# A change to a kernel

A Trainium2 kernel in raw Bass. Each change is traced through the code before it is run; then its result is given, and at the end why.

## The inputs

From the reference program:

~~~python
D_MODEL = 1024
BATCH = 1
SEQ = 256
DEPTH = 1
CONV_DIM = 512
CONV_WIDTH = 3
N_HEADS = 16
N_KV_HEADS = 4
HEAD_DIM = 64
GROUP = N_HEADS // N_KV_HEADS
CMP_LEN = 32
CMP_STRIDE = 16
CMP_HIDDEN = 256
SEL_LEN = 64
SEL_TOP = 16
WINDOW = 512
Q_BLOCK = 64
N_NSA_BRANCHES = 3
D_FF = -(-8 * D_MODEL // (3 * 256)) * 256
EPS = 1e-6
Q_COLS = N_HEADS * HEAD_DIM
KV_COLS = N_KV_HEADS * HEAD_DIM
IN_SIZES = (CONV_DIM, CONV_DIM, CONV_DIM, Q_COLS,
            KV_COLS, KV_COLS, KV_COLS, KV_COLS, KV_COLS, KV_COLS,
            N_NSA_BRANCHES * N_HEADS, D_MODEL, D_MODEL)
IN_COLS = sum(IN_SIZES)
MIX_WIDTH = D_MODEL
DA_HEADS = 4
DA_QK_DIM = 64
DA_V_DIM = 2 * DA_QK_DIM
DA_WIDTH = DA_HEADS * DA_V_DIM
GLA_HEADS = 4
GLA_V_DIM = 64
GLA_K_DIM = GLA_V_DIM // 2
GLA_WIDTH = GLA_HEADS * GLA_V_DIM
GLA_GATE_RANK = 16
GLA_GATE_NORM = 16.0
GLA_CHUNK = 64
POOL_WINDOWS = (2, 4, 8, 16)
POOL_GROUPS = 4
POOL_WIDTH = MIX_WIDTH - DA_WIDTH - GLA_WIDTH
DA_V_COLS = DA_WIDTH
def setup_inputs(seed=0):
    out = dict(first_inputs(seed))
    for name, value in second_inputs(seed + 1).items():
        if name != "x":
            out[name + "_2"] = value
    return out
def setup_inputs(seed=0):
    import zlib
    import numpy as np
    out = dict(_drawn_inputs(seed))
    spreads = {}
    factors = {'cmp_pos_k': 21.53, 'lambda_vecs_2': 4.532, 'gla_gate_b_2': 5.755}
    for name, (base, spread) in spreads.items():
        noise = np.random.default_rng([zlib.crc32(name.encode()), seed]).standard_normal(out[name].shape)
        drawn = base * np.exp(spread * noise) if base else spread * noise
        out[name] = jnp.asarray(drawn.astype(out[name].dtype))
    for name, factor in factors.items():
        out[name] = (out[name] * factor).astype(out[name].dtype)
    return out
~~~

## The kernel

This version passes the check below. Parts that the changes do not touch are left out, as marked.

~~~python
import math
import numpy as np
from contextlib import ExitStack
import concourse.bass as bass
from concourse import mybir
F32 = mybir.dt.float32
F32R = mybir.dt.float32r
I32 = mybir.dt.int32
BF16 = mybir.dt.bfloat16
ALU = mybir.AluOpType
ACT = mybir.ActivationFunctionType
AX = mybir.AxisListType
S = 256
# ... lines 14 to 16 left out
SLOT = 2048
NRAW, NSPL = 4, 3
NCH = 20
# ... lines 20 to 23 left out
        self.e, self.sem, self.n = e, sem, 0
# ... lines 25 to 32 left out
    def take(self, n, sem, value):
        if n in self.until:
            self.e.wait_ge(*self.until[n])
        self.until[n] = (sem, value)
def flatten(v):
    return v.rearrange("p a b -> p (a b)")
def halves(h):
    return slice(512 * h, 512 * h + 512)
def program(nc, A, out):
    with ExitStack() as ctx:
        def sb(name, shape, dt=F32):
            return ctx.enter_context(nc.sbuf_tensor(name, shape, dt))
        def sem(name):
            return ctx.enter_context(nc.semaphore("s_" + name))
# ... lines 47 to 49 left out
        AA = sb("AA", [128, NCH, 2, S], F32R)
        RAW = [sb(f"RAW{i}", [128, SLOT]) for i in range(NRAW)]
        HI = [sb(f"HI{i}", [128, SLOT], F32R) for i in range(NSPL)]
        LO = [sb(f"LO{i}", [128, SLOT], F32R) for i in range(NSPL)]
        QT = sb("QT", [128, 2, 4, S])
# ... lines 55 to 57 left out
        PT = sb("PT", [128, 2, 512])
# ... lines 59 to 62 left out
        TMP = sb("TMP", [128, 2, 512])
        ident = sb("ident", [128, 128])
# ... lines 65 to 70 left out
        W2K = sb("W2K", [128, 2, 128])
        W2V = sb("W2V", [128, 2, 64])
        HT = sb("HT", [128, 2, 2, 60])
        KC = sb("KC", [128, 2, 64])
        GATE = sb("GATE", [128, 2, 3, 16])
# ... lines 76 to 78 left out
        CST = sb("CST", [128, 512])
        OH = sb("OH", [33, 384])
        REL = sb("REL", [33, 4])
# ... lines 82 to 96 stand in the diff
        SCALED2 = [flatten(v[:, :, :]) for v in (PR, TMP)]
        SCRAP2 = flatten(PT[:, :, :])
        QK = flatten(SGC[:, :, :]).rearrange("p (t n) -> p t n", t=2)
        V2 = flatten(SGA[:, 0:4, :]).rearrange("p (t n) -> p t n", t=2)
        GQ, GK, LR, ONES = QT[:, 1, 0, :], QT[:, 1, 1, :], QT[:, 1, 2, :], QT[:, 1, 3, :]
# ... lines 102 to 114 left out
        POOLED = [CG[:, 1, :], flatten(LV[:, :, :])]
        MX = 8
        POOL_STEPS = 16
        x_in = [sem(f"x_in{i}") for i in range(4)]
        unit0_in, row_in = sem("unit0_in"), sem("row_in")
# ... lines 120 to 126 stand in the diff
        gate_sb = sem("gate_sb")
        gain2, final_x, normal_x, pool_step = sem("gain2"), sem("final_x"), sem("normal_x"), sem("pool_step")
        states0, scan_ones, lr_act = sem("states0"), sem("scan_ones"), sem("lr_act")
# ... lines 130 to 133 left out
        turn_pe, turn_hi, turn_lo = sem("turn_pe"), sem("turn_hi"), sem("turn_lo")
        keys_pe, keys_sb = sem("keys_pe"), sem("keys_sb")
# ... lines 136 to 145 stand in the diff
        weight_sb, pturn_pe, pturn_sb, o_pe = sem("weight_sb"), sem("pturn_pe"), sem("pturn_sb"), sem("o_pe")
        cg_pe, cg_sb, up_pe, up_sb, bg_pe, bg_sb = (sem(n) for n in ("cg_pe", "cg_sb", "up_pe", "up_sb", "bg_pe", "bg_sb"))
# ... lines 148 to 156 left out
        tm_pe, tm_sb, fm_pe, fm_sb = sem("tm_pe"), sem("tm_sb"), sem("fm_pe"), sem("fm_sb")
# ... lines 158 to 160 left out
        z_pe, z_mul, z_dve, z_act, soft_act = (sem(n) for n in ("z_pe", "z_mul", "z_dve", "z_act", "soft_act"))
# ... lines 162 to 169 left out
        units = []
        def cols(w, c0, n, done, value):
            units.append((w.rearrange("(t p) n -> p t n", p=128)[:, :, c0:c0 + n], w.shape[0] // 128, n, done, value))
        def wrows(w, k0, done, value):
            units.append((w.rearrange("(t p) n -> p t n", p=128)[:, k0:k0 + 2, :], 2, w.shape[1], done, value))
        def ffn_units(g, u, d, ff0, acc0):
            for lo, hi in ((0, 6), (6, 11)):
                for i in range(lo, hi):
                    cols(g, 256 * i, 256, fg_pe, ff0 + 2 * i + 2)
                    cols(u, 256 * i, 256, fu_pe, ff0 + 2 * i + 2)
                for i in range(lo, hi):
                    wrows(d, 2 * i, acc_pe, acc0 + (42 if i == 9 else 4 * i + 4))
        w1 = A["w_in"][0]
        QO, KO, GBO = 1536, 2560, 4096
        cols(w1, KO + 512, 256, keys_pe, 2)
# ... lines 185 to 198 stand in the diff
        for i in range(2):
            for o, done in ((512, cg_pe), (1024, up_pe), (0, bg_pe)):
                cols(w1, o + 256 * i, 256, done, 2 * i + 2)
        for i in range(4):
            cols(w1, GBO + 48 + 256 * i, 256, gate_pe, 2 * i + 2)
# ... lines 204 to 207 left out
        for i in range(4):
            cols(A["w_attn_out"][0], 256 * i, 256, mix_pe, 2 * i + 2)
        for i in range(4):
            wrows(A["w_o"][0], 2 * i, acc_pe, (4, 8, 14, 16)[i])
        ffn_units(A["w_gate"][0], A["w_up"][0], A["w_down"][0], 0, 16)
        w2in = A["w_in_2"][0]
# ... lines 214 to 220 stand in the diff
        cols(w2in, 2320, 256, tm_pe, 14)
        cols(w2in, 1280, 256, tm_pe, 16)
        cols(w2in, 2064, 256, tm_pe, 18)
        for i, value in ((3, 64), (0, 68), (1, 74), (2, 76)):
            wrows(A["w_out_2"][0], 2 * i, acc_pe, value)
        ffn_units(A["w_gate_2"][0], A["w_up_2"][0], A["w_down_2"][0], 22, 76)
        landed, total = [], [0] * NRAW
# ... lines 228 to 234 stand in the diff
        steps, ends = [], []
        for t in range(2):
            for c in range(2):
                steps += in_round(c, t, 0) + ([(None, 0, t, 0)] if c == 0 else []) + in_round(c, t, 1)
                ends.append(len(steps) - 1)
        NSTEP = len(steps)
        CMP = [s for s in range(NSTEP) if steps[s][0] is None]
        SCORE, OB = [B[2], B[3], B[4]], B[7]
        begins, score_no = [], []
        for s in range(NSTEP):
            if steps[s][0] is None or steps[s][1] % 2 == 0:
                begins.append(s)
            score_no.append(len(begins))
        FILL_AT = [2 if i % 4 == 0 else 1 for i in range(NSTEP + 2)]
# ... lines 249 to 256 stand in the diff
                return ring[i % size][:, :].rearrange("p (t j h d) -> p t j h d", h=2, j=2, d=64)[:, :, k, :, :]
            return ring[i % size][:, k * nk * n // 2:(k + 1) * nk * n // 2]
# ... lines 259 to 270 left out
        def _(e):
            for h in range(2):
                e.dma_start(X[:, 0, halves(h)], A["x"][0, 0:128, halves(h)]).then_inc(x_in[h], 16)
                if h == 0:
                    e.dma_start(GAIN[0:128:64, :], A["g_mix"][0, :].rearrange("(a n) -> a n", a=2)).then_inc(row_in, 16)
            for i, (src, nk, n, _, _) in enumerate(units):
                if i >= NRAW:
                    e.wait_ge(split_lo, 2 * (i - NRAW) + 2)
                dst = RAW[i % NRAW][:, 0:nk * n].rearrange("p (t n) -> p t n", t=nk)
                if i == 0:
                    e.dma_start(dst[:, 0:4, :], src[:, 0:4, :]).then_inc(unit0_in, 16)
                    e.dma_start(dst[:, 4:8, :], src[:, 4:8, :]).then_inc(raw_in[0], 16)
                    for h in range(2):
                        e.wait_ge(x_in[2 + h], 16)
                elif len(src.shape) == 4:
                    for h in range(2):
                        e.dma_start(dst[:, :, 128 * h:128 * h + 128], src[:, :, h, :]).then_inc(raw_in[i % NRAW], 16)
                else:
                    e.dma_start(dst, src).then_inc(raw_in[i % NRAW], 16)
# ... lines 290 to 295 left out
        def _(e):
            def gain(i, src):
                e.dma_start(GB[:, i, :], src.partition_broadcast(128)).then_inc(gain_in[i], 16)
            e.memset(ones[:, :], 1.0).then_inc(setup, 1)
            e.memset(ident[:, :], 0.0).then_inc(setup, 1)
# ... lines 301 to 304 left out
            def root(n, dst, src, k=2):
                e.wait_ge(mean_sb, n)
                e.tensor_tensor(dst, src, ROOT[:, 0:k], ALU.pow).then_inc(root_sb, 1)
            e.dma_start(VR[0:12, :], A["conv_w"][0].rearrange("k (c p) -> (k c) p", p=128)).then_inc(rows_in, 16)
            e.dma_start(VR[12:28, :], A["cmp_pos_k"][0].rearrange("(l a) d -> l (a d)", a=2)).then_inc(rows_in, 16)
            e.dma_start(VR[28:44, :], A["cmp_pos_v"][0].rearrange("(l a) d -> l (a d)", a=2)).then_inc(rows_in, 16)
            e.dma_start(VR[44:46, :], A["pool_scale_2"][0, :].rearrange("(c p) -> c p", p=128)).then_inc(rows_in, 16)
            e.dma_start(VR[46:47, :], A["gla_gate_b_2"]).then_inc(rows_in, 16)
            e.wait_ge(setup, HALF)
            root(1, ST[:, 6:8], ST[:, 4:6])
            for i, n in ((47, "q_norm_g_2"), (48, "k_norm_g_2"), (50, "gla_norm_g_2")):
                for a in range(2):
                    e.dma_start(VR[i:i + 1, 64 * a:64 * a + 64], A[n]).then_inc(rows_in, 16)
            e.dma_start(VR[49:50, :], A["da_subln_g_2"]).then_inc(rows_in, 16)
# ... lines 319 to 325 left out
                            pattern=[[-1, 128]], channel_multiplier=1).then_inc(setup, 1)
            e.memset(maskc[:, :, :], 0.0).then_inc(setup, 1)
            e.wait_ge(setup, 9)
# ... lines 329 to 334 stand in the diff
                e.dma_start(W2K[:, :, 64 * c:64 * c + 64], A["cmp_w2_k"][0].rearrange("(t p) n -> p t n", p=128)).then_inc(first_in, 16)
            e.dma_start(W2V[:, :, :], A["cmp_w2_v"][0].rearrange("(t p) n -> p t n", p=128)).then_inc(first_in, 16)
# ... lines 337 to 341 left out
            e.dma_start(OH[:, :], A["c_onehot"]).then_inc(first_in, 16)
            e.dma_start(REL[0:32, :], A["rel_bias_2"]).then_inc(first_in, 16)
            e.wait_ge(setup, GMASK)
# ... lines 345 to 351 stand in the diff
            e.wait_ge(setup, FAR)
            e.memset(hmask[:, :], 0.0).then_inc(setup, 1)
# ... lines 354 to 360 left out
            def gates(dst, first):
                for ch in range(8):
                    e.wait_ge(gate_tanh, first + ch + 1)
                    e.tensor_scalar(dst[:, ch, :], dst[:, ch, :], 0.5, 0.5, ALU.mult, ALU.add).then_inc(gate_sb, 1)
# ... lines 365 to 431 left out
        def _(e):
            own = Own(e, act_step)
            for h in range(2):
                e.dma_start(X[:, 1, halves(h)], A["x"][0, 128:256, halves(h)]).then_inc(x_in[2 + h], 16)
            def hi(i, k=None):
                for k in (0, 1) if k is None else (k,):
                    if i == 0 and k == 0:
                        e.wait_ge(unit0_in, 16)
                    elif k == 0 or i == 0:
                        e.wait_ge(raw_in[i % NRAW], landed[i])
                        if i >= NSPL:
                            e.wait_ge(units[i - NSPL][3], units[i - NSPL][4])
                    e.activation(pieces(HI, NSPL, i, k), pieces(RAW, NRAW, i, k), ACT.Copy).then_inc(split_hi, 1)
            def turned(n, bank, c0, t):
                e.wait_ge(turn_pe, n + 1 - 4 * (n >= 8))
                e.activation(AH[:, c0:c0 + 4, t * 128:t * 128 + 128], bank[:, :].rearrange("p (c q) -> p c q", c=4),
                             ACT.Copy).then_inc(turn_hi, 1)
# ... lines 449 to 457 left out
            for h in range(2):
                e.wait_ge(gained_sb, 2 + h)
                e.activation(TOK[:, 1, halves(h)], TOK[:, 1, halves(h)], ACT.Copy, scale=ST[:, 7:8]).then_inc(scaled_act, 1)
# ... lines 461 to 467 left out
            def keys(br, c):
                e.wait_ge(keys_pe, 2 * br + c + 1)
                e.activation(KT[:, br, c, :], B[c][:, 0:S], ACT.Copy).then_inc(keys_sb, 1)
            def values(br, t):
                e.wait_ge(vals_pe, 2 * br + t + 1)
                e.activation(VV[:, br, t, :], B[t][:, 0:256], ACT.Copy).then_inc(vals_sb, 1)
            keys(0, 0)
            hi(2, 0)
            keys(0, 1)
            hi(2, 1)
# ... lines 478 to 530 stand in the diff
                k, q = s % 2, s % 3
                e.wait_ge(most_sb, s + 1)
                if s >= 2:
# ... lines 534 to 544 left out
            def turned_weights(s):
                e.wait_ge(pturn_pe, s + 1)
                dst = PT[:, s % 2, :]
                if s in CMP:
                    dst = TMP[:, steps[s][2], :]
                elif s >= 2:
                    e.wait_ge(o_pe, s - 1)
                e.activation(dst, B[5 + s % 2][:, :], ACT.Copy).then_inc(pturn_sb, 1)
            def taken(n):
                e.wait_ge(o_pe, ends[n] + 1)
                d = slice(n // 2 * 128, n // 2 * 128 + 128)
                e.activation(AH[:, 12 + 4 * (n % 2):16 + 4 * (n % 2), d], OB[:, :].rearrange("p (c q) -> p c q", c=4),
                             ACT.Copy).then_inc(turn_hi, 1)
            def gates(dst, u, first):
                for i in range(4):
                    hi(u + i + 2)
                    for c in range(2):
                        ch = 2 * i + c
                        e.wait_ge(gate_pe, first + ch + 1)
                        e.activation(dst[:, ch, :], B[c][:, 0:S], ACT.Tanh, scale=0.5).then_inc(gate_tanh, 1)
# ... lines 565 to 685 left out
            def token_major(n, bank, dst, t):
                e.wait_ge(tm_pe, n)
                e.activation(dst, bank[:, 0:256], ACT.Copy, scale=ST[:, 28 + t:29 + t]).then_inc(tm_sb, 1)
            def qk_squares(part):
                for t in range(2):
                    e.wait_ge(tm_sb, 4 * part + 3 + t)
                    c = halves(part)
                    e.activation(SCALED2[t][:, c], QK[:, t, c], ACT.Square, scale=0.125).then_inc(qk_sq, 1)
            def qk_turned(part, dst, col):
                for t in range(2):
                    e.wait_ge(qkturn_pe, 2 * part + t + 1)
                    e.activation(dst[:, :, t * 128:t * 128 + 128], B[5 + t][:, :].rearrange("p (h q) -> p h q", h=4),
                                 ACT.Copy, scale=VT[:, col:col + 1]).then_inc(qkturn_sb, 1)
# ... lines 699 to 708 left out
            hi(U_TWO + 4)
            qk(2, (4, 1))
            spread(2)
            hi(U_TWO + 5)
# ... lines 713 to 719 stand in the diff
            hi(U_TWO + 6, 1)
            hi(U_TWO + 7)
# ... lines 722 to 729 left out
            def decays():
                e.wait_ge(scan_dve, 1)
                e.activation(E1, BB, ACT.Exp, scale=1.0 / 16).then_inc(decay_act, 1)
                e.activation(E2, BB, ACT.Exp, scale=-1.0 / 16).then_inc(decay_act, 1)
                e.wait_ge(scan_dve, 2)
                for c in range(4):
                    e.activation(KE[:, 64 * c:64 * c + 64], BB[:, 64 * c:64 * c + 64], ACT.Exp, bias=ST[:, 16 + c:17 + c],
                                 scale=-1.0 / 16).then_inc(decay_act, 1)
# ... lines 738 to 748 left out
            def second_turned(i):
# ... lines 750 to 752 left out
                e.activation(PT[:, i % 2, :], B[(5, 5, 6)[i]][:, :], ACT.Copy).then_inc(d_turn_sb, 1)
# ... lines 754 to 759 left out
            def mixed(n, pe, src, dst, col):
# ... lines 761 to 763 left out
                e.activation(dst, src, ACT.Copy, scale=VT[:, col:col + 1]).then_inc(mturn_hi, 1)
# ... lines 765 to 818 left out
        def _(e):
            own = Own(e, dve_step)
            def lo(i, k=None):
                for k in (0, 1) if k is None else (k,):
                    e.wait_ge(split_hi, 2 * i + k + 1)
                    e.tensor_tensor(pieces(LO, NSPL, i, k), pieces(RAW, NRAW, i, k), pieces(HI, NSPL, i, k),
                                    ALU.subtract).then_inc(split_lo, 1)
            def turned(n, bank, c0, t):
                e.wait_ge(turn_hi, n + 1)
                d = slice(t * 128, t * 128 + 128)
                e.tensor_tensor(AL[:, c0:c0 + 4, d], bank[:, :].rearrange("p (c q) -> p c q", c=4), AH[:, c0:c0 + 4, d],
                                ALU.subtract).then_inc(turn_lo, 1)
            def rsqrt(dst, ms, n):
# ... lines 832 to 834 left out
                for i in range(3):
# ... lines 836 to 840 left out
                    last = e.scalar_tensor_tensor(dst if i == 2 else y, t, 1.5, y, ALU.add, ALU.mult)
# ... lines 842 to 849 left out
            e.scalar_tensor_tensor(ST[:, 4:6], ST[:, 0:4:2], EPS, ST[:, 1:4:2], ALU.add, ALU.add).then_inc(mean_sb, 1)
# ... lines 851 to 865 left out
            def block_sums(kv, src, c):
# ... lines 867 to 870 left out
                for half in range(2):
                    for par in range(2):
                        s0 = B[c][half * 64:half * 64 + 64, par:S]
                        i0 = bass.AP(s0.tensor, s0.offset, [list(s0.ap[0]), [2, 16], [16, 15]])
                        pos = VT[par * 64:par * 64 + 64, 12 + 16 * kv:28 + 16 * kv]
                        x = e.tensor_tensor(xv[par * 64:par * 64 + 64, :, 2 * c + half, :], i0,
                                            pos.unsqueeze(2).to_broadcast([64, 16, 15]), ALU.add)
# ... lines 878 to 885 stand in the diff
            block_low(0, SGC)
            lo(3, 1)
            block_sums(1, SGA, 0)
            lo(4)
            block_sums(1, SGA, 1)
# ... lines 891 to 912 stand in the diff
                k, q = s % 2, s % 3
                br, g, t, h0 = steps[s]
                e.wait_ge(score_pe, score_no[s])
                if br is None:
# ... lines 917 to 921 left out
                    for c in range(2):
                        dst, src = compressed_scores(SCORE[q], pr, c)
# ... lines 924 to 930 left out
                    e.tensor_tensor(pr, pr, nm.unsqueeze(2).to_broadcast([128, 16, 32]), ALU.subtract).then_inc(most_sb, 1)
# ... lines 932 to 935 left out
            def weights(s):
# ... lines 937 to 939 left out
                gate = GATE[:, t, 0, :] if br is None else GATE[:, t, 1 + br, 4 * g + h0:4 * g + h0 + n]
# ... lines 941 to 953 left out
            def taken(n):
                e.wait_ge(turn_hi, 5 + n)
                d, c = slice(n // 2 * 128, n // 2 * 128 + 128), 12 + 4 * (n % 2)
                e.tensor_tensor(AL[:, c:c + 4, d], OB[:, :].rearrange("p (c q) -> p c q", c=4), AH[:, c:c + 4, d],
                                ALU.subtract).then_inc(turn_lo, 1)
# ... lines 959 to 1127 left out
            def feature_major(n, bank, dst, p=128, scale=1.0):
                e.wait_ge(fm_pe, n)
                e.scalar_tensor_tensor(dst, bank[0:p, 0:S], scale, RR[0:p, :], ALU.mult, ALU.mult).then_inc(fm_sb, 1)
# ... lines 1131 to 1284 left out
        def _(e):
            take = Banks(e).take
            def unit_ready(i, k):
                e.wait_ge(split_lo, 2 * i + k + 1)
            def chunks(nk, part):
                return range(nk) if part is None else range(part * nk // 2, (part + 1) * nk // 2)
            def stationary(i, c0, dst, ch, new, when=None, n=128):
                hi, lo, nk = view(HI, i), view(LO, i), units[i][1]
                heads = len(units[i][0].shape) == 4
                for t in range(nk):
                    if heads and t == 0:
                        unit_ready(i, c0 // 128)
                    elif new and t == 0:
                        unit_ready(i, 0 if when else 1)
                    elif new and when and t == nk // 2:
                        unit_ready(i, 1)
                    if when and t % (nk // 2) == 0:
                        e.wait_ge(when[0], when[1 + 2 * t // nk])
                    ah, al = AH[:, ch + t, :], AL[:, ch + t, :]
                    for k, (w, a) in enumerate(((hi, ah), (hi, al), (lo, ah))):
                        x = e.matmul(dst, w[:, t, c0:c0 + n], a, start=(t == 0 and k == 0),
                                     stop=(t == nk - 1 and k == 2))
                return x
            def both(i, c0, dst, ch, new, when=None, part=None):
                hi, lo, nk = view(HI, i), view(LO, i), units[i][1]
# ... lines 1310 to 1325 left out
            def moving(i, c0, n, dst, ch, tt, new, first=True, last=True, when=None, part=None):
                hi, lo, nk = view(HI, i), view(LO, i), units[i][1]
# ... lines 1328 to 1362 left out
            def keys(i, br, c):
                take(c, keys_sb, 2 * br + c + 1)
                stationary(i, 128 * c, B[c][:, 0:S], 0, c == 0).then_inc(keys_pe, 1)
            def values(i, br, t):
                take(t, vals_sb, 2 * br + t + 1)
                moving(i, 0, 256, B[t][:, 0:256], 0, t, t == 0).then_inc(vals_pe, 1)
# ... lines 1369 to 1393 left out
            e.transpose(B[5][:, 0:51], VR[0:51, :], ident[0:51, 0:51]).then_inc(rows_pe, 1)
            for kv in range(2):
# ... lines 1396 to 1446 stand in the diff
            def scores(s):
                br, g, t, h0 = steps[s]
                if br is None:
# ... lines 1450 to 1478 left out
            def outputs(s):
                k = s % 2
                br, g, t, h0 = steps[s]
                first, last = s == 0 or s - 1 in ends, s in ends
# ... lines 1483 to 1497 left out
                blocks = PT[:, k, :].rearrange("p (b a q) -> p a b q", a=2, q=128)
                for kb in range(t + 1):
                    for odd in range(2):
                        r = slice(64 * odd, 64 * odd + 64)
                        v = VV[:, br, kb, 64 * g:64 * g + 64]
                        if t == 0:
                            o, w = 256 * (g % 2), blocks[:, odd]
                            dst = OB[r, o:o + 256].rearrange("p (b q) -> p b q", b=2)
                        else:
                            o, w = 256 * (g % 2) + 64 * h0, PT[:, k, 256 * odd + 128 * kb:256 * odd + 128 * kb + 128]
                            dst = OB[r, o:o + 128]
# ... lines 1509 to 1600 left out
            def ffn(first, f0, resid0, n, nspread, targets, turns, begin):
                for i in range(11):
                    g, u = ffn_unit(first, "gate", i), ffn_unit(first, "up", i)
                    for c in range(2):
                        if i == 0:
                            both(g, 128 * c, B[c], 0, c == 0, (turn_lo, n + 2, n + 4) if c == 0 else None,
                                 part=1).then_inc(fg_pe, 1)
# ... lines 1608 to 1624 left out
            def spread(n, bank):
                e.wait_ge(diag_sb, 2 * n)
                take(bank, spread_sb, n)
                e.matmul(B[bank][:, 0:S], ones[:, :], PT[:, 0, 0:S], start=True, stop=True).then_inc(spread_pe, 1)
# ... lines 1629 to 1632 left out
            def qk_begun(t):
                take((1, 0)[t], tm_sb, t + 1)
                moving(U_TWO, 0, 256, B[(1, 0)[t]][:, 0:256], 0, t, t == 0, when=(turn_lo, 14, 16) if t == 0 else None, part=0)
            last_pair(U_WO + 2, acc_banks, 4, mix_lo, (6, 8), [TOK[:, t, :] for t in range(2)], 8, gate_begun(U_FF1, 0, 8))
            ffn(U_FF1, 0, 4, 8, 1, SCALED2, 12, qk_begun)
            def token_major(i, n, banks):
                for t in range(2):
# ... lines 1640 to 1649 stand in the diff
                w = 128 * (t + 1)
                for m in range(2):
# ... lines 1652 to 1658 left out
            def second_turn(i):
                bank = (5, 5, 6)[i]
# ... lines 1661 to 1665 left out
            def second_outputs(i):
                t, h0, n = SECOND[i]
                w, bank = 128 * (t + 1), (7, 4)[t]
# ... lines 1669 to 1684 left out
            for t in range(2):
                moving(U_TWO, 0, 256, B[(1, 0)[t]][:, 0:256], 0, t, t == 0, when=(turn_lo, 14, 16) if t == 0 else None,
                       part=1).then_inc(tm_pe, 1)
# ... lines 1688 to 1691 left out
            def qk_turn(part):
                for t in range(2):
                    e.wait_ge(qkn_sb, 2 * part + t + 1)
                    take(5 + t, qkturn_sb, 2 * part + t + 1)
                    for h in range(4):
                        o = 512 * part + 128 * h
# ... lines 1698 to 1709 stand in the diff
            second_scores(0)
            token_major(U_TWO + 6, 9, (0, 1))
            second_scores(1)
            token_major(U_TWO + 7, 11, (7, 4))
# ... lines 1714 to 1838 left out
~~~

## The check

Each version is built for the chip and then run in the instruction-level simulator with its race detector on. The run must end, and the outputs must be finite and agree with the reference within bounds. A version can fail by a data race, a semaphore race, a deadlock, NaN or inf, wrong values, a read of memory that it has not written, or a refusal by the build. The simulator fills memory that was never written with NaN and refuses most reads of bytes that still belong to an earlier tile.

## Change 1, to the kernel above

~~~diff
--- before.py
+++ after.py
@@ -82,15 +82,15 @@
         ones = sb("ones", [128, 128])
         RR = sb("RR", [128, S])
         LV = sb("LV", [128, 4, 64])
-        GW = sb("GW", [16, 128])
+        GW = sb("GW", [80, 128])
         PW = sb("PW", [128, 2, 64])
         ROOT = sb("ROOT", [128, 8])
         hmask = sb("hmask", [128, 256])
         B = [ctx.enter_context(nc.psum_tensor(f"B{i}", [128, 512], F32)) for i in range(8)]
         bias_rows = nc.dram_tensor("bias_rows", (4, 128, ROW), F32, kind="Internal").ap()
         AH, AL = AA[:, :, 0, :], AA[:, :, 1, :]
-        BLOCKS = [AA[:, 12 + 4 * kv:16 + 4 * kv, :, :].rearrange("p c a n -> p (c a n)").rearrange("p (a n) -> p a n", a=2)
-                  for kv in range(2)]
+        BLOCKS = [AA[:, 12 + 4 * kv:16 + 4 * kv, :, :].rearrange("p c a n -> p (c a n)")
+                  .rearrange("p (l a n) -> p l a n", a=2, n=64) for kv in range(2)]
         VB = SGA[:, 4:8, :]
         BI = QT[:, 0, :, :].rearrange("p a b -> p (a b)").rearrange("p (h k) -> p h k", h=4)
         G2 = flatten(SGA[:, 0:4, :])
@@ -120,7 +120,7 @@
         raw_in = [sem(f"raw_in{i}") for i in range(NRAW)]
         gain_in = [sem("gain0_in"), sem("gain1_in")]
         rows_in, first_in, second_in = sem("rows_in"), sem("first_in"), sem("second_in")
-        FIRST_IN, SECOND_IN = 80, 48
+        FIRST_IN, SECOND_IN = 80, 64
         bias_moved, out_done = sem("bias_moved"), sem("out_done")
         setup = sem("setup")
         ONE, IDENT, HALF, IDENTB, MASKF, MASKC, KC0, VB0, UP0, GMASK, FAR, HMASK = 1, 3, 4, 6, 8, 10, 11, 12, 13, 16, 17, 22
@@ -136,10 +136,10 @@
         vals_pe, vals_sb = sem("vals_pe"), sem("vals_sb")
         rows_pe, rows_sb = sem("rows_pe"), sem("rows_sb")
         block_pe, block_sb, block_hi, block_lo = sem("block_pe"), sem("block_sb"), sem("block_hi"), sem("block_lo")
-        gates_pe, gates_tanh, gturn_pe, gates_sb = sem("gates_pe"), sem("gates_tanh"), sem("gturn_pe"), sem("gates_sb")
+        gates_pe, gates_act, gturn_pe, gates_sb = sem("gates_pe"), sem("gates_act"), sem("gturn_pe"), sem("gates_sb")
         q_pe, q_sb = sem("q_pe"), sem("q_sb")
         hid_pe, hid_act, hid_dve = sem("hid_pe"), sem("hid_act"), sem("hid_dve")
-        hturn_pe, hturn_sb = sem("hturn_pe"), sem("hturn_sb")
+        hturn_pe, pads = sem("hturn_pe"), sem("pads")
         ck_pe, ck_sb, cv_pe, cv_sb = sem("ck_pe"), sem("ck_sb"), sem("cv_pe"), sem("cv_sb")
         rel_pe, rel_sb = sem("rel_pe"), sem("rel_sb")
         score_pe, masked_sb, most_sb, exp_sb = sem("score_pe"), sem("masked_sb"), sem("most_sb"), sem("exp_sb")
@@ -185,14 +185,16 @@
         cols(w1, KO, 256, block_pe, 2)
         cols(w1, KO + 256, 256, block_pe, 4)
         cols(w1, GBO, 48, gates_pe, 1)
+        U_Q, U_HID = (4, 7, 10, 11), (5, 8)
         for u in range(4):
             c, jj = u // 2, u % 2
             units.append((w1.rearrange("(t p) n -> p t n", p=128)[:, :, QO + 512 * c:QO + 512 * c + 512]
                           .rearrange("p t (h j) -> p t h j", h=2)[:, :, :, 128 * jj:128 * jj + 128], 8, 256, q_pe, 2 * u + 2))
-        for kv, n in enumerate(("cmp_w1_k", "cmp_w1_v")):
-            for i in range(2):
-                units.append((A[n][0].rearrange("(t p) n -> p t n", p=128)[:, 8 * i:8 * i + 8, :], 8, 256,
-                              hid_pe, 2 * kv + i + 1))
+            if u < 2:
+                n = ("cmp_w1_k", "cmp_w1_v")[u]
+                for i in range(2):
+                    units.append((A[n][0].rearrange("(t p) n -> p t n", p=128)[:, 8 * i:8 * i + 8, :], 8, 256, hid_pe,
+                                  2 * u + i + 1))
         cols(w1, KO + 768, 256, vals_pe, 2)
         cols(w1, KO + 1024, 256, keys_pe, 4)
         cols(w1, KO + 1280, 256, vals_pe, 4)
@@ -214,7 +216,7 @@
         for i, o in enumerate((0, 256, 512)):
             cols(w2in, o, 256, tm_pe, 2 * i + 2)
         cols(w2in, 768, 256, tm_pe, 8)
-        cols(w2in, 2048, 128, fm_pe, 1)
+        cols(w2in, 2048, 16, fm_pe, 1)
         cols(w2in, 1536, 256, fm_pe, 3)
         cols(w2in, 1792, 256, tm_pe, 10)
         cols(w2in, 1024, 256, tm_pe, 12)
@@ -228,7 +230,7 @@
         for i, unit in enumerate(units):
             total[i % NRAW] += 32 if len(unit[0].shape) == 4 else 16
             landed.append(total[i % NRAW])
-        U_KEYS, U_BLOCK, U_GATES, U_Q, U_HID, U_VALS = 0, 1, 3, 4, 8, 12
+        U_KEYS, U_BLOCK, U_GATES, U_VALS = 0, 1, 3, 12
         U_FILL, U_MIX, U_WO, U_FF1, U_TWO, U_OUT, U_FF2 = 13, 31, 35, 39, 72, 83, 87
         def in_round(c, t, br):
             return [(br, 2 * c + half, t, h0) for h0 in range(0, 4, 4 // (t + 1)) for half in range(2)]
@@ -249,8 +251,14 @@
         def view(ring, i):
             _, nk, n, _, _ = units[i]
             return ring[i % NSPL][:, 0:nk * n].rearrange("p (t n) -> p t n", t=nk)
+        def beside(i):
+            return HI[i % NSPL][:, 0:1024].rearrange("p (t a n) -> p t a n", a=2, n=64)
         def pieces(ring, size, i, k):
             src, nk, n, _, _ = units[i]
+            if n < 64:
+                if ring is RAW:
+                    return ring[i % size][:, 0:nk * n].rearrange("p (t n) -> p t n", t=nk)[:, 4 * k:4 * k + 4, :]
+                return beside(i)[:, 4 * k:4 * k + 4, (0 if ring is HI else 1), 0:n]
             if len(src.shape) == 4:
                 if ring is RAW:
                     return ring[i % size][:, :].rearrange("p (t h j d) -> p t j h d", h=2, j=2, d=64)[:, :, k, :, :]
@@ -329,6 +337,8 @@
             e.affine_select(out=maskc[:, :, :], in_=maskc[:, :, :], compare_op=ALU.is_ge, fill=NEG, base=-31,
                             pattern=[[128, 2], [-16, 32]], channel_multiplier=1).then_inc(setup, 1)
             e.memset(KC[:, :, :], 0.0).then_inc(setup, 1)
+            for kv in range(2):
+                e.memset(BLOCKS[kv][:, :, 0, 60:64].bitcast(F32), 0.0).then_inc(pads, 1)
             e.memset(VB, 0.0).then_inc(setup, 1)
             e.memset(UP[:, :, 0:2], 0.0).then_inc(setup, 1)
             for c in range(2):
@@ -345,7 +355,8 @@
             e.memset(REL[32:33, :], NEG).then_inc(setup, 1)
             e.dma_start(LV[:, :, :], A["lambda_vecs_2"][0].rearrange("a d -> (a d)").partition_broadcast(128)
                         .rearrange("p (a d) -> p a d", a=4)).then_inc(second_in, 16)
-            e.dma_start(GW[:, :], A["gla_gate_w_2"][0]).then_inc(second_in, 16)
+            for r in (0, 64):
+                e.dma_start(GW[r:r + 16, :], A["gla_gate_w_2"][0]).then_inc(second_in, 16)
             e.dma_start(PW[:, :, :], A["pool_w_2"][0].rearrange("(c a) i o -> (a i) c o", a=2)).then_inc(second_in, 16)
             gain(0, A["g_final"])
             gain(1, A["g_ffn"][0, :])
@@ -478,53 +489,69 @@
             hi(3)
             def block_high(kv, src):
                 e.wait_ge(block_sb, 2 * kv + 2)
-                e.activation(BLOCKS[kv][:, 0, 0:960], flatten(src[:, 0:4, :])[:, 0:960], ACT.Copy).then_inc(block_hi, 1)
+                e.activation(BLOCKS[kv][:, :, 0, 0:60], flatten(src[:, 0:4, :])[:, 0:960].rearrange("p (l n) -> p l n", n=60),
+                             ACT.Copy).then_inc(block_hi, 1)
             block_high(0, SGC)
             hi(4)
             block_high(1, SGA)
             hi(5)
             e.wait_ge(gates_pe, 1)
-            e.activation(TMP[0:48, 0, 0:S], B[2][0:48, 0:S], ACT.Tanh, scale=0.5).then_inc(gates_tanh, 1)
-            for u in range(4):
-                c, jj = u // 2, u % 2
-                if u > 0:
-                    hi(U_Q + u + 2)
-                for k in range(2):
-                    if u == 0:
-                        hi(U_Q + 2, k)
-                    e.wait_ge(q_pe, 2 * u + k + 1)
-                    e.activation(QT[:, c, 2 * jj + k, :], B[k][:, 0:S], ACT.Copy, scale=0.125).then_inc(q_sb, 1)
-            for kv in range(2):
-                hi(U_HID + 2 * kv + 2)
-                hi(U_HID + 2 * kv + 3)
-                hid = TMP[0:60, kv, 0:256]
+            for part in range(2):
+                r = slice(64 * part, 64 * part + 48)
+                e.activation(TMP[r, 0, 0:S], B[2][r, 0:S], ACT.Copy).then_inc(gates_act, 1)
+            def queries(u, k):
+                e.wait_ge(q_pe, 2 * u + k + 1)
+                e.activation(QT[:, u // 2, 2 * (u % 2) + k, :], B[k][:, 0:S], ACT.Copy, scale=0.125).then_inc(q_sb, 1)
+            def hidden(kv):
                 e.wait_ge(hid_pe, 2 * kv + 2)
-                if kv == 0:
-                    e.wait_ge(gturn_pe, 1)
-                e.activation(hid, B[kv][0:60, 0:256], ACT.Square).then_inc(hid_act, 1)
+                e.activation(TMP[0:124, kv, 0:256], B[3 + kv][0:124, 0:256], ACT.Copy).then_inc(hid_act, 1)
+            def hidden_square(kv):
+                e.wait_ge(hturn_pe, kv + 1)
+                e.activation(TMP[:, kv, 256:376], B[5 + kv][:, 0:120], ACT.Square).then_inc(hid_act, 1)
+            def hidden_tanh(kv):
                 e.wait_ge(hid_dve, 2 * kv + 1)
-                e.activation(hid, hid, ACT.Tanh, scale=math.sqrt(2.0 / math.pi)).then_inc(hid_act, 1)
-            def turned_hidden(kv):
-                e.wait_ge(hturn_pe, kv + 1)
-                e.activation(HT[:, kv, :, :], B[5 + kv][:, 0:120].rearrange("p (c n) -> p c n", c=2), ACT.Copy,
-                             scale=0.5).then_inc(hturn_sb, 1)
-            turned_hidden(0)
-            hi(U_VALS + 2)
-            values(0, 0)
-            turned_hidden(1)
-            values(0, 1)
+                e.activation(TMP[:, kv, 256:376], TMP[:, kv, 256:376], ACT.Tanh,
+                             scale=math.sqrt(2.0 / math.pi)).then_inc(hid_act, 1)
+            hi(6, 0)
+            queries(0, 0)
+            hi(6, 1)
+            e.wait_ge(gturn_pe, 1)
+            e.activation(GATE[:, :, :, :].rearrange("p t c h -> p (t c h)"), B[6][:, 0:96], ACT.Tanh, scale=0.5).then_inc(gates_act, 1)
+            queries(0, 1)
+            hi(7)
+            hi(8)
+            hidden(0)
+            hi(9)
+            queries(1, 0)
+            hidden_square(0)
+            queries(1, 1)
+            hidden_tanh(0)
+            hi(10)
+            hi(11)
+            hidden(1)
+            hi(12)
+            queries(2, 0)
+            hidden_square(1)
+            queries(2, 1)
+            hidden_tanh(1)
+            hi(13)
+            queries(3, 0)
             e.wait_ge(ck_pe, 1)
             e.wait_ge(setup, KC0)
             for half in range(2):
                 r = slice(64 * half, 64 * half + 64)
                 e.activation(KC[r, :, 32 * half:32 * half + 15],
-                             B[0][r, 0:60].rearrange("p (c h n) -> p c h n", c=2, h=2)[:, :, half, :],
-                             ACT.Copy).then_inc(ck_sb, 1)
+                             B[2][r, 0:60].rearrange("p (c h n) -> p c h n", c=2, h=2)[:, :, half, :], ACT.Copy,
+                             scale=0.5).then_inc(ck_sb, 1)
+            queries(3, 1)
+            hi(U_VALS + 2)
             e.wait_ge(cv_pe, 1)
             e.wait_ge(setup, VB0)
             for j in range(4):
                 e.activation(VB[32 * j:32 * j + 15, :, 64 * j:64 * j + 64],
-                             B[1][0:15, 0:256].rearrange("p (g d) -> p g d", g=4), ACT.Copy).then_inc(cv_sb, 1)
+                             B[7][0:15, 0:256].rearrange("p (g d) -> p g d", g=4), ACT.Copy, scale=0.5).then_inc(cv_sb, 1)
+            values(0, 0)
+            values(0, 1)
             e.wait_ge(rel_pe, 1)
             e.activation(OH[0:4, :], B[0][0:4, 0:ROW], ACT.Copy).then_inc(rel_sb, 1)
             def exponents(s):
@@ -713,7 +740,8 @@
             qk(3, (2, 3))
             qk_squares(1)
             e.wait_ge(fm_pe, 1)
-            e.activation(LR[0:16, :], B[0][0:16, 0:S], ACT.Copy).then_inc(lr_act, 1)
+            for r in (0, 64):
+                e.activation(LR[r:r + 16, :], B[0][r:r + 16, 0:S], ACT.Copy).then_inc(lr_act, 1)
             hi(U_TWO + 6, 0)
             e.wait_ge(scales_sb, 1)
             qk_turned(0, QT2, 47)
@@ -878,8 +906,8 @@
                 x.then_inc(block_sb, 1)
             def block_low(kv, src):
                 e.wait_ge(block_hi, kv + 1)
-                e.tensor_tensor(BLOCKS[kv][:, 1, 0:960], flatten(src[:, 0:4, :])[:, 0:960], BLOCKS[kv][:, 0, 0:960],
-                                ALU.subtract).then_inc(block_lo, 1)
+                e.tensor_tensor(BLOCKS[kv][:, :, 1, 0:60], flatten(src[:, 0:4, :])[:, 0:960].rearrange("p (l n) -> p l n", n=60),
+                                BLOCKS[kv][:, :, 0, 0:60], ALU.subtract).then_inc(block_lo, 1)
             block_sums(0, SGC, 0)
             lo(3, 0)
             block_sums(0, SGC, 1)
@@ -891,22 +919,26 @@
             block_low(1, SGA)
             lo(5)
             lo(6)
-            e.wait_ge(gturn_pe, 1)
-            e.tensor_scalar(GATE[:, :, :, :].rearrange("p t c h -> p (t c h)"), B[6][:, 0:96], 0.5, 0.5, ALU.mult,
-                            ALU.add).then_inc(gates_sb, 1)
             lo(7)
+            e.wait_ge(gates_act, 3)
+            gate = GATE[:, :, :, :].rearrange("p t c h -> p (t c h)")
+            e.tensor_scalar(gate, gate, 0.5, 0.5, ALU.mult, ALU.add).then_inc(gates_sb, 1)
             lo(8)
             lo(9)
-            for kv in range(2):
-                lo(U_HID + 2 * kv + 2)
-                lo(U_HID + 2 * kv + 3)
-                hid, x = TMP[0:60, kv, 0:256], B[kv][0:60, 0:256]
-                e.wait_ge(hid_act, 2 * kv + 1)
+            def hidden(kv):
+                hid, x = TMP[:, kv, 256:376], B[5 + kv][:, 0:120]
+                e.wait_ge(hid_act, 3 * kv + 2)
                 own.step(e.tensor_scalar(hid, hid, 0.044715, 1.0, ALU.mult, ALU.add))
                 own.wait()
                 e.tensor_tensor(hid, hid, x, ALU.mult).then_inc(hid_dve, 1)
-                e.wait_ge(hid_act, 2 * kv + 2)
-                e.scalar_tensor_tensor(hid, hid, 1.0, x, ALU.add, ALU.mult).then_inc(hid_dve, 1)
+                e.wait_ge(hid_act, 3 * kv + 3)
+                e.scalar_tensor_tensor(flatten(HT[:, kv, :, :]), hid, 1.0, x, ALU.add, ALU.mult).then_inc(hid_dve, 1)
+            hidden(0)
+            lo(10)
+            lo(11)
+            lo(12)
+            hidden(1)
+            lo(13)
             lo(U_VALS + 2)
             e.wait_ge(gates_sb, 1)
             def most(s):
@@ -1396,51 +1428,81 @@
                 for c in range(2):
                     take(c, block_sb, 2 * kv + c + 1)
                     stationary(U_BLOCK + kv, 128 * c, B[c][:, 0:S], 0, c == 0).then_inc(block_pe, 1)
-            take(2, gates_tanh, 1)
-            stationary(U_GATES, 0, B[2][0:48, 0:S], 0, True, n=48).then_inc(gates_pe, 1)
-            for u in range(4):
-                for k in range(2):
-                    take(k, q_sb, 2 * u + k + 1)
-                    stationary(U_Q + u, 128 * k, B[k][:, 0:S], 0, True).then_inc(q_pe, 1)
-                if u == 0:
-                    e.wait_ge(gates_tanh, 1)
-                    take(6, gates_sb, 1)
-                    for t in range(2):
-                        x = e.transpose(B[6][:, 48 * t:48 * t + 48], TMP[0:48, 0, 128 * t:128 * t + 128], ident[0:48, 0:48])
-                    x.then_inc(gturn_pe, 1)
-            for kv in range(2):
-                hi, lo = BLOCKS[kv][:, 0, :], BLOCKS[kv][:, 1, :]
-                take(kv, hid_dve, 2 * kv + 2)
+            def narrow(i, n, dst):
+                unit_ready(i, 1)
+                w = beside(i).rearrange("p t a n -> p t (a n)")
+                for t in range(8):
+                    if t > 0:
+                        e.matmul(dst[0:n, 0:S], w[:, t - 1, 0:n], AL[:, t - 1, :], start=False, stop=False)
+                    if t == 7:
+                        e.matmul(dst[0:n, 0:S], w[:, t, 0:n], AL[:, t, :], start=False, stop=False)
+                    x = e.matmul(dst[0:64 + n, 0:S], w[:, t, 0:64 + n], AH[:, t, :], start=(t == 0), stop=(t == 7))
+                return x
+            take(2, gates_act, 2)
+            narrow(U_GATES, 48, B[2]).then_inc(gates_pe, 1)
+            def queries(u, k):
+                take(k, q_sb, 2 * u + k + 1)
+                stationary(U_Q[u], 128 * k, B[k][:, 0:S], 0, True).then_inc(q_pe, 1)
+            def hidden(kv):
                 e.wait_ge(block_lo, kv + 1)
+                e.wait_ge(pads, 2)
+                take(3 + kv, hid_act, 3 * kv + 1)
+                blocks = BLOCKS[kv].rearrange("p l a n -> p l (a n)")
                 for half in range(2):
-                    i = U_HID + 2 * kv + half
+                    i = U_HID[kv] + half
                     unit_ready(i, 1)
                     wh, wl = view(HI, i), view(LO, i)
                     for t in range(8):
-                        c = slice(60 * (8 * half + t), 60 * (8 * half + t) + 60)
-                        for k, (a, w) in enumerate(((hi, wh), (hi, wl), (lo, wh))):
-                            x = e.matmul(B[kv][0:60, 0:256], a[:, c], w[:, t, :], start=(half == 0 and t == 0 and k == 0),
-                                         stop=(half == 1 and t == 7 and k == 2))
+                        l, last = 8 * half + t, half == 1 and t == 7
+                        if not last:
+                            e.matmul(B[3 + kv][0:124, 0:256], blocks[:, l, 0:124], wh[:, t, :], start=(l == 0), stop=False)
+                        x = e.matmul(B[3 + kv][0:60, 0:256], blocks[:, l, 0:60], wl[:, t, :], start=False, stop=False)
+                        if last:
+                            x = e.matmul(B[3 + kv][0:124, 0:256], blocks[:, l, 0:124], wh[:, t, :], start=False, stop=True)
                     x.then_inc(hid_pe, 1)
-            for kv in range(2):
-                e.wait_ge(hid_dve, 2 * kv + 2)
-                take(5 + kv, hturn_sb, kv + 1)
+            def summed_turn(dst, src, n, columns):
+                for part in range(2):
+                    r = slice(64 * part, 64 * part + n)
+                    x = e.matmul(dst, src[r, columns], ident[r, r], start=(part == 0), stop=(part == 1))
+                return x
+            def hidden_turn(kv):
+                e.wait_ge(hid_act, 3 * kv + 1)
+                take(5 + kv, hid_dve, 2 * kv + 2)
                 for c in range(2):
-                    x = e.transpose(B[5 + kv][:, 60 * c:60 * c + 60], TMP[0:60, kv, 128 * c:128 * c + 128], ident[0:60, 0:60])
+                    x = summed_turn(B[5 + kv][:, 60 * c:60 * c + 60], TMP[:, kv, :], 60, slice(128 * c, 128 * c + 128))
                 x.then_inc(hturn_pe, 1)
-                values(U_VALS, 0, kv)
-            e.wait_ge(hturn_sb, 2)
+            queries(0, 0)
+            e.wait_ge(gates_act, 2)
+            take(6, gates_act, 3)
+            for t in range(2):
+                x = summed_turn(B[6][:, 48 * t:48 * t + 48], TMP[:, 0, :], 48, slice(128 * t, 128 * t + 128))
+            x.then_inc(gturn_pe, 1)
+            queries(0, 1)
+            hidden(0)
+            queries(1, 0)
+            hidden_turn(0)
+            queries(1, 1)
+            hidden(1)
+            queries(2, 0)
+            hidden_turn(1)
+            queries(2, 1)
+            e.wait_ge(hid_dve, 2)
             e.wait_ge(first_in, FIRST_IN)
-            take(0, ck_sb, 2)
+            take(2, ck_sb, 2)
             for c in range(2):
-                x = e.matmul(B[0][:, 0:60], W2K[:, c, :], HT[:, 0, c, :], start=(c == 0), stop=(c == 1))
+                x = e.matmul(B[2][:, 0:60], W2K[:, c, :], HT[:, 0, c, :], start=(c == 0), stop=(c == 1))
             x.then_inc(ck_pe, 1)
-            take(1, cv_sb, 4)
+            queries(3, 0)
+            e.wait_ge(hid_dve, 4)
+            take(7, cv_sb, 4)
             for g in range(4):
                 for c in range(2):
-                    x = e.matmul(B[1][0:15, 64 * g:64 * g + 64], HT[:, 1, c, 15 * g:15 * g + 15], W2V[:, c, :],
+                    x = e.matmul(B[7][0:15, 64 * g:64 * g + 64], HT[:, 1, c, 15 * g:15 * g + 15], W2V[:, c, :],
                                  start=(c == 0), stop=(c == 1))
             x.then_inc(cv_pe, 1)
+            queries(3, 1)
+            for t in range(2):
+                values(U_VALS, 0, t)
             e.wait_ge(setup, FAR)
             take(0, rel_sb, 1)
             e.matmul(B[0][0:4, 0:ROW], REL[:, :], OH[:, :], start=True, stop=True).then_inc(rel_pe, 1)
@@ -1640,10 +1702,7 @@
                     take(banks[t], tm_sb, n + t)
                     moving(i, 0, 256, B[banks[t]][:, 0:256], 0, t, t == 0).then_inc(tm_pe, 1)
             def feature_major(i, c, n, bank, p=128):
-                if n > 1:
-                    take(bank, fm_sb, n - 1)
-                else:
-                    take(bank, lr_act, 1)
+                take(bank, fm_sb, n - 1)
                 stationary(i, 128 * c, B[bank][:, 0:S], 0, c == 0).then_inc(fm_pe, 1)
             def second_scores(i):
                 t, h0, n = SECOND[i]
@@ -1698,12 +1757,15 @@
                         x = e.transpose(B[5 + t][:, 128 * h:128 * h + 128], QK[:, t, o:o + 128], ident[:, :])
                     x.then_inc(qkturn_pe, 1)
             qk_turn(0)
-            feature_major(U_TWO + 4, 0, 1, 0)
+            take(0, lr_act, 2)
+            narrow(U_TWO + 4, 16, B[0]).then_inc(fm_pe, 1)
             feature_major(U_TWO + 5, 0, 2, 4)
             e.wait_ge(second_in, SECOND_IN)
-            e.wait_ge(lr_act, 1)
+            e.wait_ge(lr_act, 2)
             take(1, z_mul, 1)
-            e.matmul(B[1][:, 0:S], GW[:, :], LR[0:16, :], start=True, stop=True).then_inc(z_pe, 1)
+            for r in (0, 64):
+                x = e.matmul(B[1][:, 0:S], GW[r:r + 16, :], LR[r:r + 16, :], start=(r == 0), stop=(r == 64))
+            x.then_inc(z_pe, 1)
             qk_turn(1)
             feature_major(U_TWO + 5, 1, 3, 7)
             e.wait_ge(qkturn_sb, 4)
~~~

### Trace

1. Hunks in order.
- `GW` grows to 80 rows. `BLOCKS` becomes [p, l=16, a=2, n=64] over `AA` chunks 12 to 19. `SECOND_IN` goes to 64.
- `gates_tanh` and `hturn_sb` go; `gates_act` and `pads` come.
- Unit order changes: `U_Q=(4,7,10,11)`, `U_HID=(5,8)`. The low-rank gate unit shrinks to 16 columns.
- `beside` and `pieces` put narrow lows inside `HI`.
- GPSIMD adds pad memsets and a second `GW` DMA.
- ScalarE, VectorE and TensorE sequences for gates, queries and hidden are interleaved, using banks 0 to 7.
- `LR` gets rows 64:80, and z becomes two matmuls.

2. Unit indices. Units 0 keys, 1 and 2 blocks, 3 gates. The loop appends u=0 at 4, hidden K at 5 and 6, u=1 at 7, hidden V at 8 and 9, u=2 at 10, u=3 at 11, then values at 12. `2 * u + i + 1` gives `hid_pe` 1, 2, 3, 4. The tables agree, and the total stays the same, so `U_FILL=13` stands.

3. Narrow pieces. Unit 3 has nk=8, n=48. `beside(3)` is `HI[0][:, 0:1024]` as [p,8,2,64]; highs go to columns 0:48, lows to 64:112. `narrow` loads columns 0:112, so 48:64 are read without being written by this unit. Were they ever written? Unit 0 filled all 2048 columns of `HI[0]`, so they are finite. They yield only rows 48:64 of the bank, and ScalarE reads rows 0:48 and 64:112. For `U_TWO + 4` = 76, slot 1 was filled by wide units long before, and rows 16:64 are not read. Overwrite order: ACT waits for unit i-3's done value, and VectorE's `lo` waits for `split_hi`, so the lows also follow the old matmuls.

4. Sum in `narrow`. t=0 starts on 112 rows with high and low times `AH`; each later t adds `w[t-1]`·`AL[t-1]` on rows 0:48; t=7 also adds `AL[7]` before the stopping matmul. All three products appear once per t. `start` appears once, on the widest output, so the written bits cover quadrants 0 to 3 before the narrower writes.

5. Hidden product. l=0 starts with 124 rows, and `wl` follows on 0:60. For l=15 `wl` precedes the final stop. Columns 60:64 come from the GPSIMD memsets; `pads` counts 2 and PE waits `pads, 2`. Columns 64:124 are lows by `block_low`, guarded by `block_lo`, which itself follows `block_hi`. 16·2·64 = 2048 fits four chunks of 512. No unwritten bytes enter.

6. ScalarE against PE, first trips. PE: gates (`split_lo` 8), q_pe 1. ACT copies `gates_act` 1, 2, runs `hi(6,0)`, takes q(0,0), runs `hi(6,1)`, waits `gturn_pe`. PE waits `gates_act, 2` and does the turn before q(0,1). ACT tanh makes `gates_act` 3; VectorE waits for that after `lo(7)`. `lo(7)` needs `hi(7)`, which needs q_pe 2; of the lows, PE's q(0,1) needs only `lo(4)`. No cycle.

7. Middle trip. PE hidden(0) needs `lo(5)`, `lo(6)`; `hi(6)` is already issued. `hid_pe` 1 frees `hi(8)`, 2 frees ACT hidden(0) (`hid_act` 1) and `hi(9)`. PE q(1,0) needs `lo(7)`, then `hidden_turn(0)`. ACT square makes `hid_act` 2. VectorE, past `lo(9)`, makes `hid_dve` 1; ACT q(1,1), tanh makes 3; VectorE makes `hid_dve` 2. PE hidden(1) uses units 8 and 9, whose lows precede VectorE's hidden(0).

8. Last trip. `hi(10)` needs q_pe 4, `hi(11)` hid_pe 3, `hi(12)` hid_pe 4. PE q(2,0) needs `lo(10)`. `hidden_turn(1)` needs `hid_act` 4, set by ACT before q(2,0) is read. VectorE hidden(1) waits 5 and 6, matching square and tanh. `hi(13)` needs q_pe 6. Compressed keys need `hid_dve` 2; q(3,0); `hid_dve` 4; cv; q(3,1). ACT awaits q_pe 7, `ck_pe`, q_pe 8, `hi(14)`, `cv_pe`, `vals_pe`: the same order. Every wait is met.

9. Banks. Bank 2: `take(2, ck_sb, 2)` waits for `gates_act` 2. Bank 5 is read by ACT, then VectorE; released at `hid_dve` 2, after both. Bank 6: `hidden_turn(1)` waits `gates_act` 3, ACT's only gate read there. Banks 0 and 1 pass from `q_sb` 7 and 8 to values. Any earlier users of banks 3, 4 and 7 stand in lines that are left out.

10. Buffer `TMP`. ACT hidden(0) overwrites the gate rows only after `gturn_pe` 1. Columns 256:376 alternate ACT, VectorE, ACT, VectorE by `hid_act` and `hid_dve`; `own.wait()` covers VectorE's own pair. Other early users of these columns stand in no printed line under the name `TMP`.

11. Values. Copy, sum-turn, then `Tanh` at 0.5 gives the gate as before. Hidden: x², ·0.044715+1, ·x, tanh, (+1)·x, and 0.5 moved to `KC` and `VB` copies; both matmuls are linear. The GELU is intact.

12. `summed_turn` issues K=60 (or 48) matmuls at rows 0 and then 64 into the same bank, and z does so with K=16 at rows 0 and 64. The Trainium skill, on PSUM, says row tiles may not write one bank at once, and that software must keep them apart. Nothing but the PE queue separates `part` 0 from 1; the TensorE page says different row groups run concurrently, start and end in program order. On silicon this is a real collision danger. Whether the check's simulator models it is not shown; the two share one engine and its in-order queue, so a detector of unordered engine accesses would see them as ordered. This stays open as the main risk. Arithmetic is right: `ident[r, r]` at 64:124 is an identity, operands share partitions, and `start` is only on part 0.

13. z path. Second DMAs: `LV`, two `GW`, `PW` = 4·16 = 64. ACT writes `LR` rows 0:16 and 64:80 from `B[0]`, rows that `narrow` wrote; PE waits `lr_act, 2` and bank 0 releases at 2. `fm_pe` 1 still comes from this unit, and `feature_major` n=2 keeps `fm_sb` 1.

14. Weighing. Semaphore counts, unit order and written bytes all close. The riskiest new access is the row-64 matmul in `summed_turn` accumulating into the row-0 bank; for data order the queue and `start=(part == 0)` close it, while the collision is not closed by a wait. Second is the pad read, closed by `e.wait_ge(pads, 2)`. The forecast is a pass, with a bank conflict report as the main alternative.

Verdict before the run: it passes the check (chance of passing: 73 in 100).

### Result

The version failed with a data race.

~~~text
PsumBankConflict: PSUM bank conflict (core 0): PE WRITE(B6) and the earlier PE WRITE(B6) both use PSUM bank 6, partitions 0-31, and nothing orders them: the earlier instruction is PE instruction #228 and engine PE is only synchronized with PE instructions through #203. PSUM collision: two Tensor Engine matmuls from different row tiles (stationary operands at SBUF partitions 0 and 64, tiling mode 64x128) write the same PSUM bank quadrant (partitions 0-127 and 0-127) without ordering. The PE array runs different row tiles of one tiling mode concurrently; on trn2 this is NRT error 1004 (PSUM_COLLISION) at 4 or more fp32 columns per matmul and silently wrong sums at 1-2 columns.
Prior Instruction I-3951 :  PE Matmult wait:S[s_turn_lo]>=4 out=[dt.float32@B6_set:[[512, 128], [1, 48]]] in=[dt.float32@ident_set:[[128, 48], [1, 48]], dt.float32@TMP_set:[[1024, 48], [1, 128]]] start_tensor_calc=True stop_tensor_calc=False tile_size=(64, 128) tile_position=(0, 0) 
Current Instruction I-3952 :  PE Matmult out=[dt.float32@B6_set:[[512, 128], [1, 48]]] in=[dt.float32@ident_set+8256:[[128, 48], [1, 48]], dt.float32@TMP_set+65536:[[1024, 48], [1, 128]]] start_tensor_calc=False stop_tensor_calc=True tile_size=(64, 128) tile_position=(64, 0) 
~~~

## Trying a fix

Step 12 found it: `summed_turn` writes bank 6 from row tiles (0, 0) and (64, 0), instructions I-3951 and I-3952 (the earlier is PE #228), and the z pair repeats it. The repair tried here keeps each sum in one row tile, over finite middle rows.

~~~diff
--- before.py
+++ after.py
@@ -340,4 +340,5 @@
             for kv in range(2):
                 e.memset(BLOCKS[kv][:, :, 0, 60:64].bitcast(F32), 0.0).then_inc(pads, 1)
+            e.memset(GW[0:64, :], 0.0).then_inc(pads, 1)
             e.memset(VB, 0.0).then_inc(setup, 1)
             e.memset(UP[:, :, 0:2], 0.0).then_inc(setup, 1)
@@ -356,4 +357,5 @@
             e.dma_start(LV[:, :, :], A["lambda_vecs_2"][0].rearrange("a d -> (a d)").partition_broadcast(128)
                         .rearrange("p (a d) -> p a d", a=4)).then_inc(second_in, 16)
+            e.wait_ge(pads, 3)
             for r in (0, 64):
                 e.dma_start(GW[r:r + 16, :], A["gla_gate_w_2"][0]).then_inc(second_in, 16)
@@ -498,5 +500,5 @@
             e.wait_ge(gates_pe, 1)
             for part in range(2):
-                r = slice(64 * part, 64 * part + 48)
+                r = slice(64 * part, 64 + 48 * part)
                 e.activation(TMP[r, 0, 0:S], B[2][r, 0:S], ACT.Copy).then_inc(gates_act, 1)
             def queries(u, k):
@@ -741,6 +743,6 @@
             qk_squares(1)
             e.wait_ge(fm_pe, 1)
-            for r in (0, 64):
-                e.activation(LR[r:r + 16, :], B[0][r:r + 16, 0:S], ACT.Copy).then_inc(lr_act, 1)
+            for r in (slice(0, 64), slice(64, 80)):
+                e.activation(LR[r, :], B[0][r, 0:S], ACT.Copy).then_inc(lr_act, 1)
             hi(U_TWO + 6, 0)
             e.wait_ge(scales_sb, 1)
@@ -1446,5 +1448,5 @@
             def hidden(kv):
                 e.wait_ge(block_lo, kv + 1)
-                e.wait_ge(pads, 2)
+                e.wait_ge(pads, 3)
                 take(3 + kv, hid_act, 3 * kv + 1)
                 blocks = BLOCKS[kv].rearrange("p l a n -> p l (a n)")
@@ -1464,5 +1466,5 @@
                 for part in range(2):
                     r = slice(64 * part, 64 * part + n)
-                    x = e.matmul(dst, src[r, columns], ident[r, r], start=(part == 0), stop=(part == 1))
+                    x = e.matmul(dst, src[0:64 + n, columns], ident[0:64 + n, r], start=(part == 0), stop=(part == 1))
                 return x
             def hidden_turn(kv):
@@ -1764,7 +1766,5 @@
             e.wait_ge(lr_act, 2)
             take(1, z_mul, 1)
-            for r in (0, 64):
-                x = e.matmul(B[1][:, 0:S], GW[r:r + 16, :], LR[r:r + 16, :], start=(r == 0), stop=(r == 64))
-            x.then_inc(z_pe, 1)
+            e.matmul(B[1][:, 0:S], GW[0:80, :], LR[0:80, :], start=True, stop=True).then_inc(z_pe, 1)
             qk_turn(1)
             feature_major(U_TWO + 5, 1, 3, 7)
~~~

Both turns now take 112 or 124 rows from partition 0, and z takes 80, so no row-64 tile remains. The identity's zeros cancel rows 48:64 or 60:64, now copied from written PSUM rows; zeros in `GW` cancel rows 16:64 of `LR`. `pads` now ends at 3, and the `GW` copies wait for it. Other counts stand. The risks are a left-out user of the newly written rows and a later fault that this one hid; a pass is more likely. Chance of passing: 77 in 100.

The patched version passed the check.

The run confirms that the patched version passes the check; it was not run on a chip. The patch cures the fault and keeps the high and low halves stacked. It gives up the paired row tiles, and `hidden` now also waits for the `GW` memset. The z hunks were not tested alone. The forecast's "now copied" is false for rows 60:64: change 1 already copied `TMP[0:124, kv, 0:256]`.

## Why change 1 failed

By the PSUM page of the Trainium skill, two row tiles of one tiling mode may not write one bank and quadrant at once, and software must synchronise them; `start` and `stop` order nothing. The fault would also show on a chip: that page measured the same collision. Before the change, each gate turn was one `e.transpose` from rows 0:48 and z was one 16-row matmul, so neither sum had a second row tile.

The trace in hindsight. Step 12 found the exact pair and then went wrong: "a detector of unordered engine accesses would see them as ordered". It assumed that one in-order queue orders PSUM writes, although it had just given the rule that excepts different row tiles. The printed slices, `64 * part` into the same `dst`, settle the conflict before any run. Step 14 rightly said that the collision "is not closed by a wait", yet it still forecast a pass and kept the bank conflict only as the alternative. Its claim that the queue and `start=(part == 0)` close the data order is wrong too, since matmuls of different row tiles can overlap and their sums can come out wrong. Step 12 had named the z matmuls as the same pattern; step 13 then checked their operands and counts, which are right, and did not return to the collision. The patched version removes the pairs in `summed_turn`, for the gates and for the hidden rows, and the z pair.

Step 8 also errs in "the same order". PE raises `ck_pe` before q_pe 7 and `cv_pe` before q_pe 8, while ScalarE waits for them the other way round. This is harmless, because the counts persist and PE's takes there ask only for earlier releases.

To carry over. When a change splits a contraction into matmuls whose operands start at different row groups, such as partitions 0 and 64, check whether they write the same PSUM bank and quadrant. In one tiling mode, queue order and an accumulation group do not order them, so they need a completion wait or an explicit drain between them, or separate banks or quadrants. Matmuls that all take the rows as one row tile, with every extra row finite and met by zeros, also avoid the fault.
